# A change to a kernel

A Trainium2 kernel in raw Bass for eight cores. Each change is traced through the code before it is run; then its result is given, and at the end why.

## The inputs

From the reference program:

~~~python
D_MODEL = 1024
BATCH = 8
SEQ = 2048
DEPTH = 2
CTX_LEN = 256
GRID_W = 64
INNER = D_MODEL
HEAD_DIM = 64
A_WIDTH = INNER // 2
B_WIDTH = INNER - A_WIDTH
B_HEADS = B_WIDTH // HEAD_DIM
B_KV_HEADS = B_HEADS // 4
KV_WIDTH = B_KV_HEADS * HEAD_DIM
CONV_WIDTH = 31
Q_BLOCK = 128
ROPE_THETA = 10000.0
C_WIDTH = INNER // 2
C_GROUPS = 4
C_GROUP_DIM = C_WIDTH // C_GROUPS
D_WIDTH = INNER - C_WIDTH
D_HEADS = D_WIDTH // HEAD_DIM
NA_ROWS = 8
NA_COLS = 16
EPS = 1e-6
NEG_INF = -1e30
N_AB = (DEPTH + 1) // 2
N_CD = DEPTH // 2
AB_Q_OFF = 2 * A_WIDTH
AB_K_OFF = AB_Q_OFF + B_WIDTH
AB_V_OFF = AB_K_OFF + KV_WIDTH
AB_Z_OFF = AB_V_OFF + KV_WIDTH
AB_IN = AB_Z_OFF + INNER
CD_Q_OFF = C_WIDTH
CD_K_OFF = CD_Q_OFF + D_WIDTH
CD_V_OFF = CD_K_OFF + D_WIDTH
CD_Z_OFF = CD_V_OFF + D_WIDTH
CD_IN = CD_Z_OFF + INNER
def setup_inputs(seed: int = 0) -> dict:
    key = jax.random.key(seed)
    ks = iter(jax.random.split(key, 32))
    nrm = lambda shape, s: jax.random.normal(next(ks), shape, jnp.float32) * s
    gain = lambda shape: 1.0 + nrm(shape, 0.05)
    return {
        "x": nrm((BATCH, SEQ, D_MODEL), 1.0),
        "c": nrm((BATCH, D_MODEL), 1.0),
        "ctx": nrm((BATCH, CTX_LEN, D_MODEL), 1.0),
        "c_ctx": nrm((D_MODEL,), 1.0),
        "ab_w_ada": nrm((N_AB, D_MODEL, 3 * D_MODEL), 0.5 * D_MODEL ** -0.5),
        "ab_b_ada": nrm((N_AB, 3 * D_MODEL), 0.01),
        "ab_norm_g": gain((N_AB, D_MODEL)),
        "ab_w_in": nrm((N_AB, D_MODEL, AB_IN), D_MODEL ** -0.5),
        "ab_conv_w": nrm((N_AB, CONV_WIDTH, A_WIDTH), CONV_WIDTH ** -0.5),
        "ab_conv_b": nrm((N_AB, A_WIDTH), 0.01),
        "ab_ln_g": gain((N_AB, A_WIDTH)),
        "ab_ln_b": nrm((N_AB, A_WIDTH), 0.01),
        "ab_q_norm_g": gain((N_AB, HEAD_DIM)),
        "ab_k_norm_g": gain((N_AB, HEAD_DIM)),
        "ab_w_out": nrm((N_AB, INNER, D_MODEL), INNER ** -0.5),
        "cd_w_ada": nrm((N_CD, D_MODEL, 3 * D_MODEL), 0.5 * D_MODEL ** -0.5),
        "cd_b_ada": nrm((N_CD, 3 * D_MODEL), 0.01),
        "cd_norm_g": gain((N_CD, D_MODEL)),
        "cd_w_in": nrm((N_CD, D_MODEL, CD_IN), D_MODEL ** -0.5),
        "cd_w_fourier": nrm((N_CD, C_GROUPS, C_GROUP_DIM, C_GROUP_DIM), C_GROUP_DIM ** -0.5),
        "cd_rpb": nrm((N_CD, D_HEADS, 2 * NA_ROWS - 1, 2 * NA_COLS - 1), 0.1),
        "cd_w_out": nrm((N_CD, INNER, D_MODEL), INNER ** -0.5),
        "final_norm_g": gain((D_MODEL,)),
    }
~~~

## The kernel

This version passes the check below. Parts that the changes do not touch are left out, as marked.

~~~python
import numpy as np
from contextlib import ExitStack
import ml_dtypes
import concourse.bass as bass
import concourse.mybir as mybir
from concourse.bass_utils import run_bass_kernel_spmd
F32 = mybir.dt.float32
BF16 = mybir.dt.bfloat16
AF = mybir.ActivationFunctionType
ALU = mybir.AluOpType
AX = mybir.AxisListType
D = 1024
S = 2048
LC = 256
T = S + LC
NT = 18
NTL = 16
KC = 8
# ... lines 19 to 22 left out
BLOCKS = [(0, 512), (512, 512), (1024, 512), (1536, 512), (2048, 256)]
# ... lines 24 to 31 left out
    def alloc(self, free_shape, dtype):
        n = int(np.prod(free_shape))
        sz = 4 if dtype == F32 else 2
        self.off = (self.off + 63) // 64 * 64
        nb = n * sz
        assert self.off + nb <= self.n, (self.off, nb, self.n)
        v = self.t[:, self.off // 2:(self.off + nb) // 2]
        self.off += nb
        if dtype == F32:
            v = v.bitcast(F32)
        if len(free_shape) == 2:
            v = v.rearrange("p (a b) -> p a b", a=free_shape[0])
        elif len(free_shape) == 3:
            v = v.rearrange("p (a b c) -> p a b c", a=free_shape[0], b=free_shape[1])
        return v
class Own:
    def __init__(self, sem):
        self.sem = sem
# ... lines 50 to 54 left out
V_CB, V_LNG, V_LNB = 48, 52, 56
V_GQ, V_GK = 92, 94
NV = 96
# ... lines 58 to 94 left out
def build():
    nc = bass.Bass("TRN2", target_bir_lowering=False)
    stack = ExitStack()
    def din(name, shape, dt=F32):
        return nc.dram_tensor(name, list(shape), dt, kind="ExternalInput").ap()
    def sb(name, shape, dt):
        return stack.enter_context(nc.sbuf_tensor(name, list(shape), dt))
    def sem(name):
        return stack.enter_context(nc.semaphore(name))
# ... lines 104 to 112 left out
    w_ada_d = [din("w_ada0", [D, 3072]), din("w_ada1", [D, 3072])]
# ... lines 114 to 125 left out
    xs1 = nc.dram_tensor("xs1", [S, D], F32, kind="Internal").ap()
# ... lines 127 to 129 left out
    YT = sb("YT", [128, KC, T], BF16)
# ... lines 131 to 133 left out
    XTB = sb("XTB", [128, 2 * D], F32)
    XT = [XTB[:, 0:D], XTB[:, D:2 * D]]
    VT = sb("VT", [128, NV], F32)
# ... lines 137 to 139 left out
    identb = sb("identb", [128, 128], BF16)
# ... lines 141 to 148 left out
    RS = sb("RS", [128, NT], F32)
    SC32 = sb("SC32", [128, 16], F32)
    SCB = sb("SCB", [128, KC, 2], BF16)
# ... lines 152 to 155 left out
    AR = Arena(ARt, AR_BYTES)
    PSt = [stack.enter_context(nc.psum_tensor(f"PS{i}", [128, 1024], F32)) for i in range(4)]
    def bank(i):
        return PSt[i // 2][:, (i % 2) * 512:(i % 2 + 1) * 512]
    def bankb(i):
        return bank(i).bitcast(BF16)
# ... lines 162 to 174 left out
    def wload(pool, Wt, s, src, c0, n, d0=0):
        pool.dma_start(out=Wt[:, :, d0:d0 + n],
                       in_=src.rearrange("(k q) n -> q k n", q=128)[:, :, c0:c0 + n]).then_inc(s, 16)
# ... lines 178 to 183 left out
    VA0 = AR.alloc([NT, 192], BF16)
# ... lines 185 to 189 left out
    AR.off = a_qt
    ROWS32 = AR.alloc([3, D], F32)
    VL = AR.alloc([128], F32)
    AR.off = a_temps
    XEXTRA = [AR.alloc([D], F32), AR.alloc([D], F32)]
    AR.off = a_temps + 14 * 1024
    GBC = AR.alloc([D], F32)
    YTf = YT[:].rearrange("p c t -> p (c t)")
    SLOT = [YTf[:, 4096 * i:4096 * (i + 1)].rearrange("p (k n) -> p k n", k=KC) for i in range(4)]
    SCR = YTf[:, 16384:18432].rearrange("p (a b) -> p a b", a=16)
    S0X = YTf[:, 0:2048].bitcast(F32)
    A0X = YTf[:, 2048:4096].bitcast(F32)
    HB0 = [YTf[:, 12288:13312], YTf[:, 13312:14336]]
# ... lines 203 to 214 stand in the diff
    ar_pe, ar_b, ar_t, ar_st = sem("row_products"), sem("row_bias_landed"), sem("rows_done"), sem("rows_stored")
# ... lines 216 to 223 stand in the diff
            xt_at[ph, t] = xt_count[xslot(ph, t)]
    def xsrc(l, t):
        if l == 0:
# ... lines 227 to 238 stand in the diff
        if t > 0:
            act.wait_ge(nm_sq, t)
        act.activation(NJUNK[:], xn0(t), AF.Square, accum_out=SS[:, t:t + 1]).then_inc(nm_sq, 1)
    def act_ht(act, n, t):
        act.wait_ge(nm_tr, n + 1)
        bk = 5 if n < NT else 7
        act.activation(HT[:, :, t * 128:(t + 1) * 128], bankb(bk).rearrange("p (k q) -> p k q", k=KC), AF.Copy).then_inc(nm_ev, 1)
    def pool_rstd(pool, n, t):
        pool.wait_ge(nm_sq, n + 1)
        pool.tensor_scalar(MSQ[:, t:t + 1], SS[:, t:t + 1], 1.0 / D, EPS, op0=ALU.mult, op1=ALU.add).then_inc(nm_ms, 1)
        pool.wait_ge(nm_ms, n + 1)
        pool.tensor_tensor(RS[:, t:t + 1], MSQ[:, t:t + 1], NHB[:, 0:1], op=ALU.pow).then_inc(nm_rs, 1)
    def dve_modulate0(dve, t):
        dve.wait_ge(nm_rs, t + 1)
        if t == 0:
            dve.wait_ge(ad_s, 6)
            dve.wait_ge(ad_pe, 8)
        dve.scalar_tensor_tensor(xn0(t), xn0(t), RS[:, t:t + 1], A0[wsel(t)], op0=ALU.mult, op1=ALU.mult).then_inc(nm_t, 1)
        dve.wait_ge(nm_t, t + 1)
        if t >= 2:
            dve.wait_ge(nm_tr, t - 1)
        dve.tensor_tensor(HB0[t % 2], xn0(t), S0[wsel(t)], op=ALU.add).then_inc(nm_hb, 1)
    def pe_transpose0(pe, t):
        pe.wait_ge(nm_hb, t + 1)
# ... lines 263 to 266 left out
        m.then_inc(nm_tr, 1)
    def sp_setup(sp):
        sp.dma_start(out=ident32[:], in_=ident_d).then_inc(d_id, 16)
        sp.dma_start(out=VL[0:NV, :], in_=vecs).then_inc(d_vl, 16)
        sp.dma_start(out=ROWS32[0:1], in_=ada0_rows_d.rearrange("(o r) n -> o r n", o=1)).then_inc(d_rw, 16)
        for t in range(4):
            sp_x0(sp, t)
        sp.dma_start(out=MASK32[:], in_=mask32_d).then_inc(d_cw4, 16)
        sp.dma_start(out=W4T[:], in_=conv_w4_d).then_inc(d_cw4, 16)
    def pool_setup(pool):
        pool.memset(NHB[:], -0.5).then_inc(su_pool, 1)
        for i in range(4):
            pool.dma_start(out=SLOT[i], in_=w_ada_d[0].rearrange("(k q) n -> q k n", q=128)[:, :, i * 512:(i + 1) * 512]).then_inc(d_ss[i], 16)
# ... lines 280 to 282 left out
        for c0, c1 in ((0, 15), (2063, 2078), (2334, 2352)):
            pool.memset(GLB[:, :, c0:c1], 0.0).then_inc(cv_z, 1)
        pool.memset(VA0, 1.0).then_inc(cv_z, 1)
# ... lines 286 to 292 stand in the diff
        pe.wait_ge(d_id, 16)
        pe.wait_ge(d_vl, 16)
        pe.transpose(bank(0)[:, 0:NV], VL[0:NV, :], ident32[0:NV, 0:NV]).then_inc(su_pe, 1)
        pe.wait_ge(d_rw, 16)
# ... lines 297 to 301 left out
        for blk in range(4):
            row = ROWS32[0:1, blk // 2, (blk % 2) * 512:(blk % 2 + 1) * 512]
            for w in range(2):
# ... lines 305 to 309 left out
                for k in range(KC):
                    m = pe.matmul(bank(blk + 4 * w), SCR[:, w * 8 + k, :], SLOT[blk][:, k, :], start=False, stop=(k == KC - 1))
                m.then_inc(ad_pe, 1)
# ... lines 313 to 315 left out
    def dve_setup(dve):
# ... lines 317 to 324 left out
        dve.tensor_copy(identb[:], ident32[:]).then_inc(su_dve, 1)
        dve.wait_ge(su_pe, 1)
        dve.tensor_copy(VT[:], bank(0)[:, 0:NV]).then_inc(su_dve, 1)
        dve.wait_ge(su_act, 1)
        dve.tensor_copy(SCB[:, :, 0], SC32[:, 0:8])
        dve.tensor_copy(SCB[:, :, 1], SC32[:, 8:16]).then_inc(su_dve, 1)
        dve.tensor_copy(SCR, SC32[:, 0:16].unsqueeze(2).broadcast_to([128, 16, 128])).then_inc(su_dve, 1)
        def scale(w, half):
            dve.wait_ge(ad_pe, 5 + 2 * half + w)
            sl = slice(half * 512, (half + 1) * 512)
            dve.scalar_tensor_tensor(A0[w][:, sl], bank(2 + half + 4 * w), 1.0, GBC[:, sl], op0=ALU.add, op1=ALU.mult).then_inc(ad_a, 1)
# ... lines 336 to 341 left out
        scale(1, 1)
        for t in range(1, 4):
            dve_modulate0(dve, t)
    def act_setup(act):
        act.preload_act_table_set('silu_and_others')
        act.wait_ge(su_dve, 4)
        act.activation(SC32[:], VT[:, 0:16], AF.Silu).then_inc(su_act, 1)
        def shift(w, half):
            act.wait_ge(ad_pe, 1 + 2 * half + w)
# ... lines 351 to 354 left out
        for t in range(4):
            act_square0(act, t)
            if t == 1:
                shift(0, 0)
                shift(1, 0)
# ... lines 360 to 376 stand in the diff
            sp.wait_ge(ar_t, ROW_T[r - 1])
# ... lines 378 to 394 stand in the diff
        dve.wait_ge(ar_b, ROW_B[r])
        if r > 0:
            dve.wait_ge(ar_st, 16 * r)
        dve.tensor_tensor(ROWT[0:2, :], bank(7)[0:2, :], BROW[0:2, :], op=ALU.add).then_inc(ar_t, 1)
        if r in (4, 5):
            dve.wait_ge(ar_t, ROW_T[r] - 1)
            dve.scalar_tensor_tensor(ROWT[0:2, :], ROWT[0:2, :], 1.0, GROW[0:2, :], op0=ALU.add, op1=ALU.mult).then_inc(ar_t, 1)
# ... lines 402 to 406 left out
    px_free, px_out, pv_pe, pv_act = sem("qk_psum_read"), sem("qk_ready"), sem("v_projected"), sem("v_copied")
    AR.off = a_temps
# ... lines 409 to 412 left out
    T1s = [AR.alloc([512], F32), AR.alloc([512], F32)]
    WKV = AR.alloc([KC, 256], BF16)
    AR.off = a_temps
# ... lines 416 to 423 stand in the diff
    SWAP = [i ^ 1 for i in range(32)]
    def pool_l0(pool):
# ... lines 426 to 434 stand in the diff
        wload(pool, W1, d_w1, w_in_d[1], 0, 512)
        pool.wait_ge(cv_x4[0], 1024)
# ... lines 437 to 451 stand in the diff
            cc, (c0, cn, blocks) = h // 2, HALVES[h % 2]
            if h >= 2:
                sp.wait_ge(cv_tap, 5 * (cc - 1) + (2 if h % 2 == 0 else 5))
            for sh in range(4):
                for g in range(4):
                    sp.dma_start(out=X4s[h % 2][32 * sh:32 * (sh + 1), g, 0:cn],
                                 in_=GLB[32 * g:32 * (g + 1), cc, c0 + sh:c0 + sh + cn]).then_inc(cv_x4[h % 2], 16)
    def pe_l0(pe):
# ... lines 460 to 465 left out
        for b, (b0, bn) in enumerate(BLOCKS):
            for cc in range(4):
                n = 4 * b + cc
                if cc == 0:
                    pe.wait_ge(nm_ev, min(4 * b + 4, NT))
# ... lines 471 to 475 left out
                for k in range(KC):
                    m = pe.matmul(bank(0)[:, 0:bn], W0[:, k, 512 + cc * 128:512 + (cc + 1) * 128], HT[:, k, b0:b0 + bn],
# ... lines 478 to 481 left out
                for k in range(KC):
                    m = pe.matmul(bank(1)[:, 0:bn], W0[:, k, cc * 128:(cc + 1) * 128], HT[:, k, b0:b0 + bn],
                                  start=(k == 0), stop=(k == KC - 1))
# ... lines 485 to 490 stand in the diff
                q = 5 * b + i
                if b == 0 and i == 1:
                    pe.wait_ge(d_w1, w1_at['q0'])
                if q >= 3:
                    pe.wait_ge(px_free, q - 2)
                for k in range(KC):
                    w = WKV[:, k, 0:128] if i == 0 else W1[:, k, (i - 1) * 128:i * 128]
                    m = pe.matmul(bank(2 + q % 3)[:, 0:bn], w, HT[:, k, b0:b0 + bn], start=(k == 0), stop=(k == KC - 1))
                m.then_inc(px_pe, 1)
                if i >= 1:
# ... lines 501 to 515 stand in the diff
            act.wait_ge(px_pe, q + 1)
            if q >= 2:
                act.wait_ge(px_ms, q - 1)
            act.activation(SQs[q % 2][:, 0:n], bank(2 + q % 3)[:, 0:n], AF.Square).then_inc(px_sq, 1)
        def rstd(q):
# ... lines 521 to 524 left out
            act.activation(RRs[q % 2][:, 0:n], bank(6)[:, 0:n], AF.Ln, bias=EPSC[:]).then_inc(px_ln, 1)
            act.wait_ge(px_ln, q + 1)
            act.activation(RRs[q % 2][:, 0:n], RRs[q % 2][:, 0:n], AF.Exp, scale=-0.5).then_inc(px_r, 1)
        for b, (b0, bn) in enumerate(BLOCKS):
            act.preload_act_table_set('sigmoid_and_others')
            for cc in range(4):
                n = 4 * b + cc
                act.wait_ge(cv_ag, n + 1)
                if n >= 2:
# ... lines 534 to 541 stand in the diff
            for i in range(5):
                squares(5 * b + i)
                if i >= 1:
# ... lines 545 to 549 left out
            act.activation(VA0[:, b0 // 128:b0 // 128 + nt].rearrange("p t (c d) -> p t c d", d=64)[:, :, 0:3:2, :],
                           bank(7)[:, 0:bn].rearrange("p (t c d) -> p t c d", t=nt, c=2), AF.Copy).then_inc(pv_act, 1)
            rstd(5 * b + 4)
    def dve_l0(dve):
        dve.wait_ge(cv_z, 3)
        def rotate(q):
            b, i = q // 5, q % 5
            b0, bn = BLOCKS[b]
# ... lines 558 to 561 left out
            k = o_dve(dve.scalar_tensor_tensor(T1, X, VT[:, g:g + 1], COS[:, b0:b0 + bn], op0=ALU.mult, op1=ALU.mult))
            dve.wait_ge(o_dve.sem, k)
            dve.scalar_tensor_tensor(XS, XS, VT[:, g + 1:g + 2], SIN[:, b0:b0 + bn], op0=ALU.mult, op1=ALU.mult).then_inc(px_free, 1)
            dve.wait_ge(px_free, q + 1)
            k = o_dve(dve.tensor_tensor(T1, T1, XS, op=ALU.add))
            dve.wait_ge(o_dve.sem, k)
            dve.wait_ge(px_r, q + 1)
            out = KT[:, b0:b0 + bn] if i == 0 else QT[:, i - 1, b0:b0 + bn]
            dve.tensor_tensor(out, T1, RRs[q % 2][:, 0:bn], op=ALU.mult).then_inc(px_out, 1)
            dve.wait_ge(px_out, q + 1)
        for b, (b0, bn) in enumerate(BLOCKS):
            pos = 15 + b0 if b0 < S else 2078
            for cc in range(4):
                n = 4 * b + cc
                if 4 * b + 4 + cc < NT:
                    dve_modulate0(dve, 4 * b + 4 + cc)
# ... lines 578 to 590 stand in the diff
    at_s, at_e, at_v, at_d, at_r, at_y = (sem("scores_done"), sem("exp_done"), sem("values_done"), sem("denominators"), sem("recips"),
                                          sem("y_written"))
    AR.off = 0
    PTs = [AR.alloc([2, 512], BF16) for _ in range(3)]
    DEN = AR.alloc([512], F32)
    UNITS = []
    for b in range(4):
        UNITS += [(b, 0), (b, 1), (4, b), (b, 2), (b, 3)]
    STEPS0 = []
    for u, (b, p) in enumerate(UNITS):
        keys = list(range(NT)) if b < 4 else [16, 17]
# ... lines 602 to 607 stand in the diff
            q0, qn = BLOCKS[b]
            if n == 0:
                pe.wait_ge(px_out, 25)
                pe.wait_ge(cv_glu, 20)
                pe.wait_ge(pv_act, 5)
                pe.wait_ge(nm_ev, NT)
# ... lines 614 to 619 left out
        def values(n):
            u, b, p, kt, first, last = STEPS0[n]
            q0, qn = BLOCKS[b]
            pe.wait_ge(at_e, n + 1)
            if first and u >= 2:
                pe.wait_ge(at_y, u - 1)
            for h in range(2):
                pe.matmul(bank(4 + u % 2)[64 * h:64 * (h + 1), 0:qn], VA0[:, kt, 128 * h:128 * h + 64], PTs[n % 3][:, h, 0:qn],
                          start=first, stop=last)
            if first and u >= 1:
                pe.wait_ge(at_d, u)
            for h in range(2):
                m = pe.matmul(bank(6)[64 * h:64 * (h + 1), 0:qn], VA0[:, kt, 64:128], PTs[n % 3][:, h, 0:qn],
                              start=first, stop=last)
            m.then_inc(at_v, 1)
        def taps(i, r):
            cc, hf, b = TAPJOBS[i]
# ... lines 637 to 640 left out
            if r == 0:
                pe.wait_ge(cv_x4[hf], 256 * (cc + 1))
# ... lines 643 to 659 left out
    def act_attn(act):
        act.preload_act_table_set('natural_log_exp_and_others')
        for n, (u, b, p, kt, first, last) in enumerate(STEPS0):
# ... lines 663 to 666 left out
            act.activation(PTs[n % 3][:, :, 0:qn], PSt[n % 2][:, :].rearrange("p (a n) -> p a n", a=2)[:, :, 0:qn],
                           AF.Exp, scale=0.125).then_inc(at_e, 1)
    def dve_attn(dve):
        def divide(u):
            b, p = UNITS[u]
            q0, qn = BLOCKS[b]
            dve.wait_ge(at_v, unit_end[u])
            if u > 0:
                dve.wait_ge(at_y, u)
# ... lines 676 to 679 left out
            dve.tensor_tensor(YT[:, 4 + p, q0:q0 + qn], bank(4 + u % 2)[:, 0:qn], DEN[:, 0:qn], op=ALU.mult).then_inc(at_y, 1)
        def tap_out(i):
            cc, hf, b = TAPJOBS[i]
            b0, bn = BLOCKS[b]
            dve.wait_ge(cv_tap, i + 1)
            dve.tensor_scalar(YT[:, cc, b0:b0 + bn], bank(7)[:, 0:bn], VT[:, V_CB + cc:V_CB + cc + 1], None, op0=ALU.add).then_inc(cv_out, 1)
        ends = {n: u for u, n in unit_end.items()}
        for n in range(1, len(STEPS0) + 1):
            if n in ends:
                divide(ends[n])
            if n - 1 in tap_at:
                tap_out(tap_at[n - 1])
    ln_sq, ln_mean, ln_var, ln_m2, ln_mn = sem("ln_squares"), sem("ln_mean"), sem("ln_meansq"), sem("ln_m2"), sem("ln_mn")
    ln_ve, ln_lg, ln_r = sem("ln_var"), sem("ln_log"), sem("ln_rstd")
    lz_pe, lz_act, lp_c, lp_t, lp_si, lp_y, lb_y = (sem("lz_projected"), sem("lz_silu"), sem("ln_centred"), sem("ln_scaled"), sem("ln_silu"),
                                                    sem("ln_out"), sem("attn_gated"))
# ... lines 696 to 702 stand in the diff
    LT1 = [AR.alloc([512], F32), AR.alloc([512], F32)]
    HB1a = AR.alloc([D], BF16)
    LSQa = AR.alloc([4, 512], BF16)
    assert AR.off <= a_glu
    AR.off = a_glu
    WO = AR.alloc([KC, D], BF16)
    M2 = AR.alloc([512], F32)
    assert AR.off <= a_temps
    AR.off = a_temps
# ... lines 712 to 718 stand in the diff
        sp.wait_ge(cv_tap, 20)
        sp.wait_ge(ar_st, 128)
        for w in range(2):
# ... lines 722 to 735 stand in the diff
        for t in range(NT):
            if t == 16:
                pool.wait_ge(lz_pe, 40)
                wload(pool, W0, d_fz, w_in_d[1], 2048, 512, 512)
                wload(pool, W0, d_w0, w_in_d[1], 1536, 512)
            pool_rstd(pool, NT + t, t)
    def pe_out0(pe):
        def stats(b):
            b0, bn = BLOCKS[b]
            if b > 0:
                pe.wait_ge(ln_mn, b)
            else:
                pe.wait_ge(at_e, len(STEPS0))
                pe.wait_ge(cv_out, 20)
            for cc in range(4):
                m = pe.matmul(bank(0)[:, 0:bn], ONESM[:], YT[:, cc, b0:b0 + bn], start=(cc == 0), stop=(cc == 3))
            m.then_inc(ln_mean, 1)
            pe.wait_ge(ln_sq, b + 1)
            if b > 0:
                pe.wait_ge(ln_ve, b)
            for cc in range(4):
                m = pe.matmul(bank(1)[:, 0:bn], ONESM[:], LSQ[b % 2][:, cc, 0:bn], start=(cc == 0), stop=(cc == 3))
# ... lines 758 to 764 stand in the diff
                m = pe.matmul(bank(2 + u % 2)[:, 0:bn], W0[:, k, c * 128:(c + 1) * 128], HT[:, k, b0:b0 + bn],
                              start=(k == 0), stop=(k == KC - 1))
            m.then_inc(lz_pe, 1)
        def project(t):
            b = t // 4
            if t == 4 * b:
                pe.wait_ge(lp_y, 4 * (b + 1))
                pe.wait_ge(lb_y, 4 * (b + 1))
            if t == 0:
                pe.wait_ge(d_wo, 16)
                pe.wait_ge(at_y, len(UNITS))
            for half in range(2):
# ... lines 777 to 779 left out
                for k in range(KC):
                    m = pe.matmul(bank(4 + u % 3), YT[:, k, t * 128:(t + 1) * 128], WO[:, k, half * 512:(half + 1) * 512],
                                  start=(k == 0), stop=(k == KC - 1))
                m.then_inc(lo_pe, 1)
        def turn(t):
# ... lines 785 to 810 stand in the diff
            if b >= 2:
                act.wait_ge(ln_var, b - 1)
            for cc in range(4):
                i = act.activation(LSQ[b % 2][:, cc, 0:bn], YT[:, cc, b0:b0 + bn], AF.Square)
            i.then_inc(ln_sq, 1)
        def stats(b):
            b0, bn = BLOCKS[b]
            act.wait_ge(ln_mean, b + 1)
            if b >= 1:
                act.wait_ge(ln_ve, b)
            act.activation(M2[:, 0:bn], bank(0)[:, 0:bn], AF.Square).then_inc(ln_m2, 1)
            if b >= 2:
                act.wait_ge(lp_y, 4 * (b - 1))
            act.activation(MNs[b % 2][:, 0:bn], bank(0)[:, 0:bn], AF.Copy).then_inc(ln_mn, 1)
            act.preload_act_table_set('natural_log_exp_and_others')
            act.wait_ge(ln_ve, b + 1)
            act.activation(VEs[b % 2][:, 0:bn], VEs[b % 2][:, 0:bn], AF.Ln).then_inc(ln_lg, 1)
            act.wait_ge(ln_lg, b + 1)
# ... lines 829 to 848 stand in the diff
            act.activation(NJUNK[:], LXN[t % 2], AF.Square, accum_out=SS[:, t:t + 1]).then_inc(nm_sq, 1)
        act.wait_ge(cv_out, 20)
        squares(0)
        stats(0)
        for b in range(5):
# ... lines 854 to 875 stand in the diff
            dve.wait_ge(ln_var, b + 1)
            dve.wait_ge(ln_m2, b + 1)
            if b >= 2:
                dve.wait_ge(lp_y, 4 * (b - 1))
            dve.scalar_tensor_tensor(VEs[b % 2][:, 0:bn], bank(1)[:, 0:bn], EPS, M2[:, 0:bn], op0=ALU.add, op1=ALU.subtract).then_inc(ln_ve, 1)
        def centre(b, c):
            b0, bn = BLOCKS[b]
            w = 4 * b + c
            if w >= 2:
                dve.wait_ge(lp_y, w - 1)
            if c == 0:
                dve.wait_ge(ln_mn, b + 1)
                dve.wait_ge(ln_r, b + 1)
            dve.tensor_tensor(LT1[w % 2][:, 0:bn], YT[:, c, b0:b0 + bn], MNs[b % 2][:, 0:bn], op=ALU.subtract).then_inc(lp_c, 1)
            dve.wait_ge(lp_c, w + 1)
            dve.tensor_tensor(LT1[w % 2][:, 0:bn], LT1[w % 2][:, 0:bn], VEs[b % 2][:, 0:bn], op=ALU.mult).then_inc(lp_t, 1)
# ... lines 892 to 905 stand in the diff
                dve.wait_ge(d_st[t % 2], 16 * min(t // 2, 8))
            for half in range(2):
                u = 2 * t + half
                sl = slice(half * 512, (half + 1) * 512)
# ... lines 910 to 944 stand in the diff
        modulate1(17)
    d_fg = sem("fg_landed")
# ... lines 947 to 949 left out
    XN = [AR.alloc([D], F32) for _ in range(4)]
    OTMP = AR.alloc([D], F32)
    FG = AR.alloc([D], F32)
    OJUNK = AR.alloc([D], BF16)
    XT3 = [XT[0], XT[1], AR.alloc([D], F32)]
    def sp_out1(sp):
        sp.dma_start(out=FG, in_=fg_d.partition_broadcast(128)).then_inc(d_fg, 16)
        def xload(t):
            if t >= 3:
                sp.wait_ge(po_xn, 2 * (t - 2))
            sp.dma_start(out=XT3[t % 3], in_=xsrc(1, t)).then_inc(d_x[t % 3], 16)
        def store(t):
            sp.wait_ge(po_y, t + 1)
            sp.dma_start(out=out_d[t * 128:(t + 1) * 128, :], in_=XN[t % 4]).then_inc(d_st[t % 4], 16)
# ... lines 964 to 971 left out
        for i in range(4):
            sp.wait_ge(d_st[i], st_before(NTL, i))
    def st_before(t, i):
        return 16 * ((8 if i < 2 else 0) + len([u for u in range(t) if u % 4 == i]))
    def pool_out1(pool):
        for t in range(NTL):
            pool.wait_ge(po_ms, t + 1)
            pool.tensor_tensor(RS[:, t:t + 1], MSQ[:, t:t + 1], NHB[:, 0:1], op=ALU.pow).then_inc(po_rs, 1)
# ... lines 980 to 990 left out
    def dve_out1(dve):
        def tail(t):
            dve.wait_ge(po_sq, t + 1)
            dve.tensor_scalar(MSQ[:, t:t + 1], SS[:, t:t + 1], 1.0 / D, EPS, op0=ALU.mult, op1=ALU.add).then_inc(po_ms, 1)
# ... lines 995 to 997 left out
            dve.scalar_tensor_tensor(XN[t % 4], XN[t % 4], RS[:, t:t + 1], FG, op0=ALU.mult, op1=ALU.mult).then_inc(po_y, 1)
        dve.wait_ge(d_g1, 16)
        for t in range(NTL):
            dve.wait_ge(d_x[t % 3], xt_at['out1', t])
            if t >= 4:
                dve.wait_ge(d_st[t % 4], st_before(t, t % 4))
            for half in range(2):
                u = 2 * t + half
                sl = slice(half * 512, (half + 1) * 512)
                dve.wait_ge(po_pe, u + 1)
                dve.tensor_tensor(OTMP[:, sl], bank(2 * (t % 2) + half), GATE[:, 0, sl], op=ALU.mult).then_inc(po_t, 1)
                dve.wait_ge(po_t, u + 1)
                dve.tensor_tensor(XN[t % 4][:, sl], OTMP[:, sl], XT3[t % 3][:, sl], op=ALU.add).then_inc(po_xn, 1)
# ... lines 1011 to 1050 left out
        sp.dma_start(out=GATE[:, 0, :], in_=ada_rows[0, 3072:4096].partition_broadcast(128)).then_inc(d_g1, 16)
        sp.dma_start(out=TAB, in_=dft_d.rearrange("p (a l n) -> p a l n", a=4, l=4)).then_inc(d_tab, 16)
        sp.dma_start(out=SGN[0:2], in_=sgn_d.rearrange("p (a n) -> p a n", a=2)).then_inc(d_tab, 16)
        sp.dma_start(out=FN, in_=nyq_d).then_inc(d_tab, 16)
# ... lines 1055 to 1131 left out
    def act_four(act):
# ... lines 1133 to 1135 left out
        act.activation(MIXN, bank(1), AF.Copy, scale=-1.0).then_inc(fg_act, 1)
# ... lines 1137 to 1144 left out
        def silu(n):
# ... lines 1146 to 1149 left out
            act.activation(SZF[g % 2][:, b * 512:(b + 1) * 512], bank(6 + n % 2), AF.Silu).then_inc(fz_act, 1)
# ... lines 1151 to 1166 left out
    def dve_four(dve):
        for a, c0 in ((0, 2047), (1, 1023)):
            dve.tensor_copy(HTR[:, :, a, :], HT[:, :, c0:c0 - 512:-1]).then_inc(ff_rev, 1)
        for lt in range(4):
            FC, FL = FCs[lt % 2], FLs[lt % 2]
            b0 = 4 * (lt % 2)
            if lt >= 2:
                dve.wait_ge(ff_l2, 4 * (lt - 1))
            for i in range(2):
                dve.wait_ge(ff_act, 2 * lt + i + 1)
                dve.wait_ge(ff_pe, 4 * lt + 2 + i + 1)
                dve.tensor_tensor(FL[:, 2 * i, :], FC[:, i, :], bank(b0 + 1 + i), op=ALU.add).then_inc(ff_l1, 1)
                dve.tensor_tensor(FL[:, 2 * i + 1, :], FC[:, i, :], bank(b0 + 1 + i), op=ALU.subtract).then_inc(ff_l1, 1)
            dve.wait_ge(ff_l1, 4 * lt + 4)
            dve.tensor_tensor(FO[:, 0, lt, :], FL[:, 0, :], FL[:, 2, :], op=ALU.add).then_inc(ff_l2, 1)
            dve.tensor_tensor(FO[:, 1, lt, :], FL[:, 0, :], FL[:, 2, :], op=ALU.subtract).then_inc(ff_l2, 1)
            dve.tensor_tensor(FO[:, 2, lt, :], FL[:, 1, :], FL[:, 3, :], op=ALU.add).then_inc(ff_l2, 1)
            dve.tensor_tensor(FO[:, 3, lt, :], FL[:, 1, :], FL[:, 3, :], op=ALU.subtract).then_inc(ff_l2, 1)
        def gate(v):
            g, par = v // 2, v % 2
            SZ = SZF[g % 2]
            dve.wait_ge(fw_pe, 2 * v + 1)
            dve.wait_ge(fz_act, 4 * (g + 1))
            dve.tensor_tensor(YT[:, g, par:1024:2], bank(4), SZ[:, par:1024:2], op=ALU.mult).then_inc(fy, 1)
            hi, lo = (2046, 1022) if par == 0 else (2047, 1023)
            dve.wait_ge(fw_pe, 2 * v + 2)
            dve.tensor_tensor(YT[:, g, hi:lo:-2], bank(5), SZ[:, hi:lo:-2], op=ALU.mult).then_inc(fy, 1)
# ... lines 1194 to 1247 left out
    def na_weights(pool, hg):
        Wn, c0 = W_of(hg)
# ... lines 1250 to 1252 left out
    def pool_na(pool):
        def bias(hg):
# ... lines 1255 to 1261 left out
        pool.wait_ge(nv_pe, NT)
# ... lines 1263 to 1271 left out
    def pe_na(pe):
# ... lines 1273 to 1282 left out
        def fill(f):
            kind, hg, b = FILLS[f]
            Wn, c0 = W_of(hg)
# ... lines 1286 to 1314 left out
        def values(n):
            hg, G, p, pack = STEPS[n]
            u = 4 * hg + G
            if p == 0 and u > 0:
                pe.wait_ge(no_a, u)
                pe.wait_ge(no_d, u)
            if p >= 2:
                pe.wait_ge(ne_m, biased[n])
            else:
                pe.wait_ge(ne_a, n + 1)
            for c, (j, i0, ni, s0, o) in enumerate(pack):
                q0 = (i0 - 4 * G) * 128
                last = p == LASTP and c == len(pack) - 1
                for h in range(2):
                    m = pe.matmul(bank(4 + h)[:, q0:q0 + ni * 128], VA[:, j, hg, 64 * h:64 * h + 128], PT[n % 3][:, h, o * 128:(o + ni) * 128],
                                  start=(p == 0), stop=last, skip_group_check=True)
            m.then_inc(np_pe, 1)
# ... lines 1332 to 1342 left out
    def act_na(act):
# ... lines 1344 to 1352 left out
        def from_fill(f):
# ... lines 1354 to 1360 left out
            elif kind == 'z':
# ... lines 1362 to 1364 left out
                act.activation(NTH, bank(6 + f % 2), AF.Tanh, scale=0.5).then_inc(nt_a, 1)
# ... lines 1366 to 1389 left out
    def dve_na(dve):
# ... lines 1391 to 1396 left out
        def from_fill(f):
            kind, hg, b = FILLS[f]
            t0, tn = BLOCKS[b]
            if kind == 'q':
# ... lines 1401 to 1403 left out
                dve.tensor_scalar(QBs[hg % 2][:, t0:t0 + tn], bank(6 + f % 2)[:, 0:tn], 0.125, None, op0=ALU.mult).then_inc(nq_d, 1)
            elif kind == 'z':
# ... lines 1406 to 1408 left out
                dve.scalar_tensor_tensor(NSZ[(nth_of(f) - 1) % 2], NTH, 1.0, bank(6 + f % 2), op0=ALU.add, op1=ALU.mult).then_inc(nz_d, 1)
# ... lines 1410 to 1418 left out
        def finish(u):
# ... lines 1420 to 1422 left out
            dve.tensor_tensor(NSZ[u % 2], NSZ[u % 2], ND, op=ALU.mult).then_inc(no_g, 1)
            dve.wait_ge(no_g, u + 1)
            dve.tensor_tensor(YT[:, 4 + hg, G * 512:(G + 1) * 512], NO, NSZ[u % 2], op=ALU.mult).then_inc(no_n, 1)
# ... lines 1426 to 1505 left out
def _consts():
# ... lines 1507 to 1521 left out
    for trig in range(2):
        for par in range(2):
            k = 2 * np.arange(512)[None, :] + par
            ph = ((l * k) % S).astype(np.float64) * (2 * np.pi / S)
# ... lines 1526 to 1605 left out
~~~

## The check

Each version is built for the chip and then run in the instruction-level simulator with its race detector on. The run must end, and the outputs must be finite and agree with the reference within bounds. A version can fail by a data race, a semaphore race, a deadlock, NaN or inf, wrong values, a read of memory that it has not written, or a refusal by the build. The simulator fills memory that was never written with NaN and refuses most reads of bytes that still belong to an earlier tile.

## Change 1, to the kernel above

~~~diff
--- before.py
+++ after.py
@@ -203,12 +203,13 @@
     GROW = YTf[:, 14336:15360].bitcast(F32)
     ROWT = YTf[:, 16384:17408].bitcast(F32)
     BROW = YTf[:, 17408:18432].bitcast(F32)
+    XS2 = [YTf[:, 8192:10240].bitcast(F32), YTf[:, 10240:12288].bitcast(F32)]
     A0 = [GATE[:, 0, :], A0X]
     S0 = [GATE[:, 1, :], S0X]
     d_x = [sem(f"xt{i}_landed") for i in range(4)]
     d_st = [sem(f"store{i}") for i in range(4)]
     d_ss = [sem(f"shift_scale{i}_landed") for i in range(4)]
-    d_rw, d_ar = sem("rows32_landed"), [sem("ada_slot0_landed"), sem("ada_slot1_landed")]
+    d_rw, d_ar = sem("rows32_landed"), sem("ada_slot_landed")
     ad_pe, ad_s, ad_a, ad_g = sem("ada0_products"), sem("ada0_shift_out"), sem("ada0_scale_out"), sem("ada0_gain")
     nm_sq, nm_ms, nm_rs, nm_t, nm_hb = sem("norm_squares"), sem("norm_meansq"), sem("norm_rstd"), sem("norm_scaled"), sem("norm_h")
     nm_tr, nm_ev = sem("norm_transposed"), sem("ht_written")
@@ -216,8 +217,8 @@
     xt_at, xt_count = {}, [0, 0, 0, 0]
     def xslot(ph, t):
         if ph == 'norm0':
-            return t if t < 4 else t % 2
-        return t % 2 if ph == 'out0' else t % 3
+            return t % 4
+        return t % 4 if ph == 'out0' else t % 3
     for ph, n in (('norm0', NT), ('out0', NT), ('out1', NTL)):
         for t in range(n):
             xt_count[xslot(ph, t)] += 16
@@ -227,12 +228,16 @@
             return x[t * 128:(t + 1) * 128, :] if t < NTL else ctx[(t - NTL) * 128:(t - NTL + 1) * 128, :]
         return xs1[t * 128:(t + 1) * 128, :]
     def xn0(t):
-        return XEXTRA[t - 2] if t in (2, 3) else XT[t % 2]
+        if t % 4 < 2:
+            return XT[t % 4]
+        return XEXTRA[t - 2] if t < 4 else XS2[t % 4 - 2]
     def wsel(t):
         return 0 if t < NTL else 1
     def sp_x0(sp, t):
-        if t >= 4:
-            sp.wait_ge(nm_hb, t - 1 if t >= 6 else t - 3)
+        if t in (6, 7):
+            sp.wait_ge(ad_pe, 8)
+        elif t >= 4:
+            sp.wait_ge(nm_hb, t - 3)
         sp.dma_start(out=xn0(t), in_=xsrc(0, t)).then_inc(d_x[xslot('norm0', t)], 16)
     def act_square0(act, t):
         act.wait_ge(d_x[xslot('norm0', t)], xt_at['norm0', t])
@@ -286,7 +291,6 @@
         for t in range(4):
             pool_rstd(pool, t, t)
         pool_row_load(pool, 0)
-        pool_row_load(pool, 1)
         pool.dma_start(out=CCSC[:], in_=ccsc_d).then_inc(d_c16, 16)
         pool.dma_start(out=WC[:], in_=w_four_d.rearrange("g m e -> m g e")).then_inc(d_c16, 16)
     def pe_setup(pe):
@@ -360,17 +364,17 @@
         shift(0, 1)
         shift(1, 1)
         for t in range(4):
-            if t == 3:
-                act_square0(act, 4)
+            if t >= 2:
+                act_square0(act, t + 2)
             act_ht(act, t, t)
     def pool_row_load(pool, r):
         if r < 2:
             pool.wait_ge(ad_pe, 8)
         else:
-            pool.wait_ge(ar_pe, r - 1)
+            pool.wait_ge(ar_pe, r)
         l, c0 = (0, 2048 + 512 * r) if r < 2 else (1, 512 * (r - 2))
-        pool.dma_start(out=SLOT[1 + r % 2], in_=w_ada_d[l].rearrange("(k q) n -> q k n", q=128)[:, :, c0:c0 + 512]).then_inc(d_ar[r % 2], 16)
-    def sp_row(sp, r):
+        pool.dma_start(out=SLOT[1], in_=w_ada_d[l].rearrange("(k q) n -> q k n", q=128)[:, :, c0:c0 + 512]).then_inc(d_ar, 16)
+    def sp_row_bias(sp, r):
         if r == 0:
             sp.wait_ge(ad_pe, 8)
         else:
@@ -378,17 +382,18 @@
         sp.dma_start(out=BROW[0:2, :], in_=rows_b_d[r]).then_inc(ar_b, 16)
         if r in (4, 5):
             sp.dma_start(out=GROW[0:2, :], in_=rows_g_d[r - 4]).then_inc(ar_b, 16)
+    def sp_row(sp, r):
         sp.wait_ge(ar_t, ROW_T[r])
         sp.dma_start(out=ada_rows[:, r * 512:(r + 1) * 512], in_=ROWT[0:2, :]).then_inc(ar_st, 16)
     ROW_T = [1, 2, 3, 4, 6, 8, 9, 10]
     ROW_B = [16, 32, 48, 64, 96, 128, 144, 160]
     def pe_row(pe, r):
-        pe.wait_ge(d_ar[r % 2], 16 * (r // 2 + 1))
+        pe.wait_ge(d_ar, 16 * (r + 1))
         pe.wait_ge(pv_act, r // 2 + 1)
         if r >= 1:
             pe.wait_ge(ar_t, ROW_T[r - 1])
         for k in range(KC):
-            m = pe.matmul(bank(7)[0:2, :], SCB[:, k, :], SLOT[1 + r % 2][:, k, :], start=(k == 0), stop=(k == KC - 1))
+            m = pe.matmul(bank(7)[0:2, :], SCB[:, k, :], SLOT[1][:, k, :], start=(k == 0), stop=(k == KC - 1))
         m.then_inc(ar_pe, 1)
     def dve_row(dve, r):
         dve.wait_ge(ar_pe, r + 1)
@@ -416,8 +421,6 @@
     X4s = [AR.alloc([4, 1324], BF16), AR.alloc([4, 1324], BF16)]
     HALVES = [(0, 1052, [0, 1]), (1024, 1323, [2, 3, 4])]
     TAPJOBS = [(cc, hf, b) for cc in range(4) for hf in range(2) for b in HALVES[hf][2]]
-    tap_part = {24 + 2 * (4 * i + r): (i, r) for i in range(len(TAPJOBS)) for r in range(4)}
-    tap_at = {n: i for n, (i, r) in tap_part.items() if r == 3}
     WQ = XTB[:].bitcast(BF16).rearrange("p (a c) -> p a c", c=32)
     W4 = W4T[:]
     OUTB = [(0, 512), (512, 512), (1024, 512), (1536, 512), (2063, 256)]
@@ -426,9 +429,10 @@
         for b in range(4):
             for t in range(KB[b + 1][0], KB[b + 1][0] + KB[b + 1][1]):
                 pool_rstd(pool, t, t)
-            if b < 3:
-                pool_row_load(pool, 2 * b + 2)
-                pool_row_load(pool, 2 * b + 3)
+            if b >= 1:
+                pool_row_load(pool, 2 * b - 1)
+                pool_row_load(pool, 2 * b)
+        pool_row_load(pool, 7)
         pool.wait_ge(cv_av, 20)
         wload(pool, W0, d_w0, w_in_d[0], 1792, 1024)
         pool.wait_ge(px_pe, 25)
@@ -437,15 +441,20 @@
         pool.wait_ge(cv_x4[1], 1024)
         pool.dma_start(out=WO, in_=w_out_d[0].rearrange("(k q) n -> q k n", q=128)).then_inc(d_wo, 16)
     def sp_l0(sp):
-        sp_x0(sp, 4)
-        sp_x0(sp, 5)
         sp.dma_start(out=COS, in_=rope_d[0]).then_inc(d_rope, 16)
         sp.dma_start(out=SIN, in_=rope_d[1]).then_inc(d_rope, 16)
-        for b in range(4):
-            for t in range(4 * b + 6, min(4 * b + 10, NT)):
-                sp_x0(sp, t)
-            sp_row(sp, 2 * b)
-            sp_row(sp, 2 * b + 1)
+        for t in range(4, 8):
+            sp_x0(sp, t)
+        sp_row_bias(sp, 0)
+        for b in range(5):
+            for cc in range(4):
+                t = 4 * b + 8 + cc
+                if t < NT:
+                    sp_x0(sp, t)
+                if b >= 1 and cc in (0, 3):
+                    sp_row(sp, 2 * b - 2 + cc // 3)
+                    if (b, cc) != (4, 3):
+                        sp_row_bias(sp, 2 * b - 1 + cc // 3)
         sp.wait_ge(cv_glu, 20)
         sp.wait_ge(px_out, 25)
         for h in range(8):
@@ -485,6 +494,8 @@
                 m.then_inc(cv_av, 1)
                 if 4 * b + 4 + cc < NT:
                     pe_transpose0(pe, 4 * b + 4 + cc)
+                if b >= 1 and cc in (0, 3):
+                    pe_row(pe, 2 * b - 2 + cc // 3)
             if b == 0:
                 pe.wait_ge(d_kv, 16)
             for i in range(5):
@@ -501,15 +512,13 @@
                     meansq(q - 1)
             if b > 0:
                 pe.wait_ge(ar_t, ROW_T[2 * b - 1])
+                pe.wait_ge(pv_act, b)
             for j in range(bn // 128):
                 for k in range(KC):
                     m = pe.matmul(bank(7)[:, j * 128:(j + 1) * 128], HT[:, k, b0 + j * 128:b0 + (j + 1) * 128], WKV[:, k, 128:256],
                                   start=(k == 0), stop=(k == KC - 1))
             m.then_inc(pv_pe, 1)
             meansq(5 * b + 4)
-            if b < 4:
-                pe_row(pe, 2 * b)
-                pe_row(pe, 2 * b + 1)
     def act_l0(act):
         def squares(q):
             n = BLOCKS[q // 5][1]
@@ -534,8 +543,8 @@
                     act.wait_ge(cv_glu, n - 1)
                 act.activation(SIGs[n % 2][:, 0:bn], bank(0)[:, 0:bn], AF.Sigmoid).then_inc(cv_sg, 1)
                 t = 4 * b + 4 + cc
-                if t + 1 < NT:
-                    act_square0(act, t + 1)
+                if t + 2 < NT:
+                    act_square0(act, t + 2)
                 if t < NT:
                     act_ht(act, t, t)
             act.preload_act_table_set('natural_log_exp_and_others')
@@ -578,13 +587,12 @@
                 dve.wait_ge(cv_sg, n + 1)
                 dve.wait_ge(cv_av, n + 1)
                 dve.tensor_tensor(GLB[:, cc, pos:pos + bn], bank(1)[:, 0:bn], SIGs[n % 2][:, 0:bn], op=ALU.mult).then_inc(cv_glu, 1)
+                if b >= 1 and cc in (0, 3):
+                    dve_row(dve, 2 * b - 2 + cc // 3)
             if b == 0:
                 dve.wait_ge(d_rope, 32)
             for i in range(5):
                 rotate(5 * b + i)
-            if b < 4:
-                dve_row(dve, 2 * b)
-                dve_row(dve, 2 * b + 1)
         dve.wait_ge(d_cw4, 32)
         dve.tensor_tensor(WQ, MASK32[:].unsqueeze(1).broadcast_to([128, 128, 32]), W4.unsqueeze(2).broadcast_to([128, 128, 32]),
                           op=ALU.mult).then_inc(cv_wq, 1)
@@ -602,6 +610,15 @@
         for kt in keys:
             STEPS0.append((u, b, p, kt, kt == keys[0], kt == keys[-1]))
     unit_end = {st[0]: n + 1 for n, st in enumerate(STEPS0)}
+    tap_part, step = {}, 20
+    for i in range(len(TAPJOBS)):
+        for r in range(4):
+            tap_part[step] = (i, r)
+            step += 3
+        done = step - 3
+        step = max([step] + [e + 7 for e in unit_end.values() if done - 4 <= e <= done + 1])
+    tap_at = {n: i for n, (i, r) in tap_part.items() if r == 3}
+    assert max(tap_part) < len(STEPS0) - 4
     def pe_attn(pe):
         def scores(n):
             u, b, p, kt, first, last = STEPS0[n]
@@ -696,7 +713,9 @@
     lo_pe, lo_t, lo_x, d_bc = sem("l0_out_projected"), sem("l0_out_gated"), sem("l0_out_xn"), sem("ada_broadcast")
     AR.off = 0
     LXN = [AR.alloc([D], F32), AR.alloc([D], F32)]
-    LSZ = [AR.alloc([4, 512], F32), AR.alloc([4, 512], F32)]
+    LSZ = [AR.alloc([512], F32), AR.alloc([512], F32)]
+    XB = [XT[0], XT[1], AR.alloc([D], F32), AR.alloc([D], F32)]
+    HB1c = AR.alloc([D], BF16)
     BSZ = [AR.alloc([512], F32), AR.alloc([512], F32)]
     VEs = [AR.alloc([512], F32), AR.alloc([512], F32)]
     MNs = [AR.alloc([512], F32), AR.alloc([512], F32)]
@@ -712,7 +731,7 @@
     A1 = AR.alloc([2, D], F32)
     S1 = AR.alloc([2, D], F32)
     LSQ = [LSQa, AR.alloc([4, 512], BF16)]
-    HB1 = [HB1a, AR.alloc([D], BF16)]
+    HB1 = [HB1a, AR.alloc([D], BF16), HB1c]
     AR.off = 0
     d_wo, d_fz, d_g1 = sem("w_out0_landed"), sem("four_z_weights_landed"), sem("gate1_landed")
     def sp_out0(sp):
@@ -722,14 +741,21 @@
             sp.dma_start(out=S1[:, w, :], in_=ada_rows[w, 1024:2048].partition_broadcast(128)).then_inc(d_bc, 16)
             sp.dma_start(out=A1[:, w, :], in_=ada_rows[w, 2048:3072].partition_broadcast(128)).then_inc(d_bc, 16)
             sp.dma_start(out=GATE[:, w, :], in_=ada_rows[w, 0:1024].partition_broadcast(128)).then_inc(d_bc, 16)
-        for t in range(NT):
-            if t >= 2:
-                sp.wait_ge(nm_hb, NT + t - 1)
-            sp.dma_start(out=XT[t % 2], in_=xsrc(0, t)).then_inc(d_x[t % 2], 16)
-            if 1 <= t <= NTL:
-                u = t - 1
-                sp.wait_ge(lo_x, 2 * (u + 1))
-                sp.dma_start(out=xs1[u * 128:(u + 1) * 128, :], in_=LXN[u % 2]).then_inc(d_st[u % 2], 16)
+        def load(t):
+            if t >= 4:
+                sp.wait_ge(nm_hb, NT + t - 3)
+            sp.dma_start(out=XB[t % 4], in_=xsrc(0, t)).then_inc(d_x[t % 4], 16)
+        load(0)
+        load(1)
+        sp.wait_ge(at_y, len(UNITS))
+        load(2)
+        load(3)
+        for t in range(NTL):
+            sp.wait_ge(lo_x, 2 * (t + 1))
+            sp.dma_start(out=xs1[t * 128:(t + 1) * 128, :], in_=LXN[t % 2]).then_inc(d_st[t % 2], 16)
+            if 3 <= t < NT - 1:
+                load(t + 1)
+        load(17)
         sp.wait_ge(d_st[0], 16 * 8)
         sp.wait_ge(d_st[1], 16 * 8)
     def pool_out0(pool):
@@ -758,7 +784,7 @@
             m.then_inc(ln_var, 1)
         def gate(b, c):
             b0, bn = BLOCKS[b]
-            u = 8 * b + c
+            u = 8 * b + 2 * (c % 4) + c // 4
             if u >= 2:
                 pe.wait_ge(lz_act, u - 1)
             for k in range(KC):
@@ -785,26 +811,26 @@
             pe.wait_ge(nm_hb, NT + t + 1)
             pe.wait_ge(nm_ev, NT + t)
             for k in range(KC):
-                m = pe.transpose(bankb(7)[:, k * 128:(k + 1) * 128], HB1[t % 2][:, k * 128:(k + 1) * 128], identb[:])
+                m = pe.transpose(bankb(7)[:, k * 128:(k + 1) * 128], HB1[t % 3][:, k * 128:(k + 1) * 128], identb[:])
             m.then_inc(nm_tr, 1)
         stats(0)
         pe.wait_ge(d_w0, w0_at['z0'])
         for b in range(5):
             for j in range(4):
-                gate(b, 2 * j)
-                gate(b, 2 * j + 1)
+                gate(b, j)
+                gate(b, 4 + j)
                 t = 4 * (b - 1) + j
-                if t >= 2:
-                    turn(t - 2)
+                if t >= 3:
+                    turn(t - 3)
                 if t >= 0:
                     project(t)
-            if b + 1 < 5:
-                stats(b + 1)
+                if j == 1 and b + 1 < 5:
+                    stats(b + 1)
         for t in (16, 17):
-            turn(t - 2)
+            turn(t - 3)
             project(t)
-        turn(16)
-        turn(17)
+        for t in (15, 16, 17):
+            turn(t)
     def act_out0(act):
         def squares(b):
             b0, bn = BLOCKS[b]
@@ -829,20 +855,17 @@
             act.activation(VEs[b % 2][:, 0:bn], VEs[b % 2][:, 0:bn], AF.Exp, scale=-0.5).then_inc(ln_r, 1)
         def gate(b, c):
             b0, bn = BLOCKS[b]
-            u = 8 * b + c
-            act.wait_ge(lz_pe, u + 1)
-            if c < 4:
-                if b >= 2:
-                    act.wait_ge(lp_y, 4 * (b - 2) + c + 1)
-                act.activation(LSZ[b % 2][:, c, 0:bn], bank(2 + u % 2)[:, 0:bn], AF.Silu).then_inc(lz_act, 1)
-            else:
-                w = 4 * b + c - 4
-                if w >= 2:
-                    act.wait_ge(lb_y, w - 1)
-                act.activation(BSZ[w % 2][:, 0:bn], bank(2 + u % 2)[:, 0:bn], AF.Silu).then_inc(lz_act, 1)
-                act.wait_ge(lp_t, w + 1)
-                act.activation(LT1[w % 2][:, 0:bn], LT1[w % 2][:, 0:bn], AF.Silu, scale=VT[:, V_LNG + c - 4:V_LNG + c - 3],
-                               bias=VT[:, V_LNB + c - 4:V_LNB + c - 3]).then_inc(lp_si, 1)
+            w = 4 * b + c
+            act.wait_ge(lz_pe, 2 * w + 1)
+            if w >= 2:
+                act.wait_ge(lp_y, w - 1)
+                act.wait_ge(lb_y, w - 1)
+            act.activation(LSZ[w % 2][:, 0:bn], bank(2)[:, 0:bn], AF.Silu).then_inc(lz_act, 1)
+            act.wait_ge(lp_t, w + 1)
+            act.activation(LT1[w % 2][:, 0:bn], LT1[w % 2][:, 0:bn], AF.Silu, scale=VT[:, V_LNG + c:V_LNG + c + 1],
+                           bias=VT[:, V_LNB + c:V_LNB + c + 1]).then_inc(lp_si, 1)
+            act.wait_ge(lz_pe, 2 * w + 2)
+            act.activation(BSZ[w % 2][:, 0:bn], bank(3)[:, 0:bn], AF.Silu).then_inc(lz_act, 1)
         def square1(t):
             act.wait_ge(lo_x, 2 * (t + 1))
             act.wait_ge(nm_sq, NT + t)
@@ -854,22 +877,21 @@
             act.preload_act_table_set('silu_and_others')
             for j in range(4):
                 t = 4 * (b - 1) + j
-                gate(b, 2 * j)
+                gate(b, j)
+                if j == 0 and b + 1 < 5:
+                    squares(b + 1)
                 if t >= 1:
                     square1(t - 1)
-                gate(b, 2 * j + 1)
-                if j == 1 and b + 1 < 5:
-                    squares(b + 1)
-                if t >= 2:
-                    act_ht(act, NT + t - 2, t - 2)
-            if b + 1 < 5:
-                stats(b + 1)
+                if t >= 3:
+                    act_ht(act, NT + t - 3, t - 3)
+                if j == 3 and b + 1 < 5:
+                    stats(b + 1)
         for t in (16, 17):
             square1(t - 1)
-            act_ht(act, NT + t - 2, t - 2)
+            act_ht(act, NT + t - 3, t - 3)
         square1(17)
-        act_ht(act, NT + 16, 16)
-        act_ht(act, NT + 17, 17)
+        for t in (15, 16, 17):
+            act_ht(act, NT + t, t)
     def dve_out0(dve):
         def stats(b):
             b0, bn = BLOCKS[b]
@@ -892,14 +914,12 @@
         def gate(b, c):
             b0, bn = BLOCKS[b]
             w = 4 * b + c
-            dve.wait_ge(lz_act, 8 * b + 4 + c + 1)
+            dve.wait_ge(lz_act, 2 * w + 2)
             dve.tensor_tensor(YT[:, 4 + c, b0:b0 + bn], YT[:, 4 + c, b0:b0 + bn], BSZ[w % 2][:, 0:bn], op=ALU.mult).then_inc(lb_y, 1)
             dve.wait_ge(lp_si, w + 1)
-            dve.tensor_tensor(YT[:, c, b0:b0 + bn], LT1[w % 2][:, 0:bn], LSZ[b % 2][:, c, 0:bn], op=ALU.mult).then_inc(lp_y, 1)
-            if c + 2 < 4:
-                centre(b, c + 2)
+            dve.tensor_tensor(YT[:, c, b0:b0 + bn], LT1[w % 2][:, 0:bn], LSZ[w % 2][:, 0:bn], op=ALU.mult).then_inc(lp_y, 1)
         def residual(t):
-            dve.wait_ge(d_x[t % 2], xt_at['out0', t])
+            dve.wait_ge(d_x[t % 4], xt_at['out0', t])
             if t >= 2:
                 dve.wait_ge(nm_t, NT + t - 1)
                 dve.wait_ge(nm_sq, NT + t - 1)
@@ -910,35 +930,33 @@
                 dve.wait_ge(lo_pe, u + 1)
                 dve.tensor_tensor(LXN[t % 2][:, sl], bank(4 + u % 3), GATE[:, wsel(t), sl], op=ALU.mult).then_inc(lo_t, 1)
                 dve.wait_ge(lo_t, u + 1)
-                dve.tensor_tensor(LXN[t % 2][:, sl], LXN[t % 2][:, sl], XT[t % 2][:, sl], op=ALU.add).then_inc(lo_x, 1)
+                dve.tensor_tensor(LXN[t % 2][:, sl], LXN[t % 2][:, sl], XB[t % 4][:, sl], op=ALU.add).then_inc(lo_x, 1)
         def modulate1(t):
             dve.wait_ge(nm_rs, NT + t + 1)
             dve.wait_ge(lo_x, 2 * t + 2)
-            dve.scalar_tensor_tensor(XT[t % 2], LXN[t % 2], RS[:, t:t + 1], A1[:, wsel(t), :], op0=ALU.mult, op1=ALU.mult).then_inc(nm_t, 1)
+            dve.scalar_tensor_tensor(XB[t % 4], LXN[t % 2], RS[:, t:t + 1], A1[:, wsel(t), :], op0=ALU.mult, op1=ALU.mult).then_inc(nm_t, 1)
             dve.wait_ge(nm_t, NT + t + 1)
-            if t >= 2:
-                dve.wait_ge(nm_tr, NT + t - 1)
-            dve.tensor_tensor(HB1[t % 2], XT[t % 2], S1[:, wsel(t), :], op=ALU.add).then_inc(nm_hb, 1)
+            if t >= 3:
+                dve.wait_ge(nm_tr, NT + t - 2)
+            dve.tensor_tensor(HB1[t % 3], XB[t % 4], S1[:, wsel(t), :], op=ALU.add).then_inc(nm_hb, 1)
         dve.wait_ge(at_y, len(UNITS))
         dve.wait_ge(d_bc, 96)
         stats(0)
+        centre(0, 0)
         for b in range(5):
-            centre(b, 0)
-            centre(b, 1)
             for j in range(4):
                 t = 4 * (b - 1) + j
-                if j == 2:
-                    gate(b, 0)
-                    gate(b, 1)
-                if j == 3:
-                    gate(b, 2)
-                    gate(b, 3)
+                if j < 3:
+                    centre(b, j + 1)
+                gate(b, j)
                 if t >= 0:
                     residual(t)
+                if j == 2 and b + 1 < 5:
+                    stats(b + 1)
                 if t >= 1:
                     modulate1(t - 1)
-            if b + 1 < 5:
-                stats(b + 1)
+                if j == 3 and b + 1 < 5:
+                    centre(b + 1, 0)
         for t in (16, 17):
             residual(t)
             modulate1(t - 1)
~~~

### Trace

1. Inventory, in diff order.
- XS2 over YTf 8192:12288; `d_ar` becomes one semaphore.
- `xslot` is t%4 for norm0 and out0; `xn0` uses XT, XEXTRA, XS2; `sp_x0` has new waits.
- `pool_row_load(1)` leaves setup; ACT squares run one tile further ahead.
- Row jobs use SLOT[1] alone; `sp_row` is split into bias and store; rows run inside the cc loops at cc 0 and 3, from b=1.
- Tap steps get a new schedule.
- out0: LSZ shrinks, XB has four slots, HB1 three; gate order is interleaved; PE, ACT, DVE and SP loops are reordered.

2. XS2. SLOT[2] is YTf 8192:12288, so XS2 is exactly that slot. Its readers are the ada0 products, and `sp.wait_ge(ad_pe, 8)` covers tiles 6 and 7. Row weights no longer go to SLOT[2]. HB0 starts at 12288. Tile 10 waits nm_hb 7, so modulate(6) is over. YT is next written in attention, by the DVE, after every modulate. The two bitcasts are 1024 fp32 each.

3. Could tile 6's DMA help meet tile 2's `d_x[2] >= 16`? SP issues it after tile 5's wait nm_hb 2. modulate(0) waits `ad_s, 6` and reads all of S0, whose second half comes from `shift(0, 1)`; ACT reaches that after squares 0 to 3. shift's body is left out, but S0 cannot be whole sooner. Tile 2's wait is therefore past. Loads from tile 8 on wait nm_hb t-3, so the slot's previous tile is modulated. Counts in `xt_at` use the same `xslot`, so values agree.

4. Moved COS/SIN loads. They are issued before nm_hb 1 now. Their allocation is left out. Formerly they followed only nm_hb 2, when XEXTRA was live. Nothing printed puts them over a setup buffer.

5. Row 1's load: `if r < 2: pool.wait_ge(ad_pe, 8)` does not wait for row 0's product, yet both use SLOT[1]. Does anything else order it? Pool at b=1 first runs pool_rstd for tiles 8 to 11 (KB is left out; nm_sq counts and the four-tile blocks imply this). rstd(11) waits nm_sq 12. ACT issues square(11) at t=9, that is b=1, cc=1, after `act.wait_ge(cv_ag, n + 1)` with n=5. PE signals cv_ag 6 after pe_row(0), which it issued at b=1, cc=0. The Trainium skill's TensorE page says matmuls start and complete in program order, so row 0's reads are finished. The missing wait is supplied transitively. From r=2 on, ar_pe r is direct. d_ar loads never overlap, so 16*(r+1) is unambiguous.

6. Row circulation. b=1: pe_row(0) needs pv_act 1, then dve_row(0) needs ar_b 16 (bias(0) issued before the loop). SP: x0(12) on nm_hb 9, sp_row(0) on ar_t 1, bias(1) on ar_t 1. cc=3: pe_row(1) needs d_ar 32 and ar_t 1; dve_row(1) needs ar_b 32 and ar_st 16. v projection waits ar_t 2 and `pv_act, b`, so bank 7 is free.
- b=2: pool's row_load(2) held ar_pe 2 before rstd(12), and PE reaches row 1 without tile 12. x0(17) sits after sp_row(2), which needs dve_row(2) at b=2, cc=0; square(17) comes at cc=3.
- b=3: row_load(4) waits ar_pe 4 before rstd(16); row 3 needs no tile 16.
- Last: row_load(7) waits ar_pe 7, pe_row(7) at b=4, cc=3. SP skips bias 8 by `(b, cc) != (4, 3)`. v at b=4 waits ROW_T[7]=10.
No cycle appears. BROW is rewritten only after ar_t; ROWT after ar_st.

7. Squares ahead. Setup does 4 and 5, l0 starts with 6 and ends with 17 at t=15: no gap or repeat. Square(8) at b=0, cc=2 needs nm_hb 5, modulate(4) at cc=0.

8. Taps. STEPS0 has 16·18+4·2=296. Unit ends: 18, 36, 38, 56, 74, 92 and so on. Jobs start at 20, 32, then 45 (e=38), 57, 69, 81 (e=74), …, 241, 253; the last part is 262 < 292, so the assert holds. Does a reordering stall? For job 5, done is 90: tap_out at n=91 precedes divide at n=92, and it needs PE only through step 90. For job 1, done is 41: divide(2) at 38 comes first, and taps at 45 wait on it. PE's placement lines are left out; keys remain step numbers.

9. Arena. LXN 8K, LSZ 4K, XB 8K, HB1c 2K, BSZ, VEs, MNs, LT1 4K each, HB1a 2K, LSQa 4K: 44 KiB, against 46 before. Loads 2 and 3 write XB[2:4], over attention data, after `sp.wait_ge(at_y, len(UNITS))`. ACT's first LSQa write follows its last Exp, hence all scores. LSZ follows lz_pe 1, behind every values matmul on PE. HB1c is DVE-written after at_y.

10. out0 indices. PE u=8b+2j uses bank 2, 8b+2j+1 bank 3. ACT waits lz_pe 2w+1 and 2w+2 and reads those banks; DVE waits lz_act 2w+2. LSZ and BSZ reuse needs lp_y and lb_y w-1: tile w-2 done. HB1: t>=3 waits nm_tr NT+t-2, transpose t-3 done. XB: load t waits nm_hb NT+t-3, modulate1(t-4) done; load(4) follows store(3), and residual(4) is later than modulate1(0).

11. Suspicion: DVE stats(b+1) at j=2 waits ln_m2, which ACT makes at j=3. What must ACT finish first? gate(b,3): lp_t from centre(b,3), issued at DVE j=2 before stats; lp_y 4b+2 from gate(b,1). square1(t-1): residual(t-1) at j=2, also before stats. act_ht(t-3): turn(t-3) at PE j=3 needs modulate1(t-3), done at DVE j=1. PE stats(b+1) at j=1 needs ln_sq from ACT j=0. All are supplied, so ACT arrives. Then ln_ve releases ACT, and centre(b+1,0) at j=3 gets ln_r.

12. Tail. PE: turn 13, project 16, turn 14, project 17, turns 15 to 17; ACT evacuates the same order; modulate1(17) needs turn(14). HT tile t-3 is overwritten only in a block whose gates PE finished. pool waits lz_pe 40, the full count. How the next phase separates from HB1c's last read is left out; dve_four reads HT with no wait of its own, which suggests a barrier, though no line shows it.

13. Weighing. No fault is established. The riskiest new access is row 1's DMA into SLOT[1], closed by `act.wait_ge(cv_ag, n + 1)` ahead of square(11) and pool_rstd(11). Next is the stats/m2 rendezvous, closed by the order centre(b,3), residual, stats. The forecast is a pass, with the remaining risk in omitted lines.

Verdict before the run: it passes the check (chance of passing: 82 in 100).

### Result

The version passed the check. It also gave the right result on a Trainium2 chip.

## Why change 1 passed

A near version deadlocked:

~~~text
DeadlockException: Deadlock detected!
simulate(): machine quiescent with 5 timeline(s) still parked — deadlock:
  Core 0: DVE waits for SP, SP waits for DVE.
  Core 0: DVE is stuck at I-10212 (EventSemaphore, just before kernel.py:402): row_bias_landed (Sem140) is 0 and must be >= 16. SP I-78 (DMACopy, kernel.py:382) would add 16, but comes 3 instructions after I-75, where SP is stuck; 9 more instructions would add to it.
  Core 0: SP is stuck at I-75 (EventSemaphore, just before kernel.py:241): norm_h (Sem136) is 9 and must be >= 10. DVE I-10218 (TensorTensor, kernel.py:265) would add 1, but comes 6 instructions after I-10212, where DVE is stuck; 26 more instructions would add to it.
[cut]
~~~

From that version to this one:

~~~diff
--- before.py
+++ after.py
@@ -375,5 +375,5 @@
         l, c0 = (0, 2048 + 512 * r) if r < 2 else (1, 512 * (r - 2))
         pool.dma_start(out=SLOT[1], in_=w_ada_d[l].rearrange("(k q) n -> q k n", q=128)[:, :, c0:c0 + 512]).then_inc(d_ar, 16)
-    def sp_row(sp, r):
+    def sp_row_bias(sp, r):
         if r == 0:
             sp.wait_ge(ad_pe, 8)
@@ -383,4 +383,5 @@
         if r in (4, 5):
             sp.dma_start(out=GROW[0:2, :], in_=rows_g_d[r - 4]).then_inc(ar_b, 16)
+    def sp_row(sp, r):
         sp.wait_ge(ar_t, ROW_T[r])
         sp.dma_start(out=ada_rows[:, r * 512:(r + 1) * 512], in_=ROWT[0:2, :]).then_inc(ar_st, 16)
@@ -445,4 +446,5 @@
         for t in range(4, 8):
             sp_x0(sp, t)
+        sp_row_bias(sp, 0)
         for b in range(5):
             for cc in range(4):
@@ -450,6 +452,8 @@
                 if t < NT:
                     sp_x0(sp, t)
-                if b >= 1 and cc in (1, 3):
-                    sp_row(sp, 2 * b - 2 + cc // 2)
+                if b >= 1 and cc in (0, 3):
+                    sp_row(sp, 2 * b - 2 + cc // 3)
+                    if (b, cc) != (4, 3):
+                        sp_row_bias(sp, 2 * b - 1 + cc // 3)
         sp.wait_ge(cv_glu, 20)
         sp.wait_ge(px_out, 25)
~~~

The delicate place is SP's order in `sp_l0`. At b=1, cc=0 the DVE runs modulate(8), bringing nm_hb to 9. Then `dve_row(dve, 2 * b - 2 + cc // 3)` with r=0 waits `ar_b` 16. modulate(9) comes only after that.

In the near version SP met the bias copy first inside `sp_row(0)` at b=1, cc=1, behind `sp_x0(13)`. Tile 13 waits `nm_hb, t - 3` = 10. The message shows exactly this: SP at I-75 with norm_h 9 of 10, the bias copy I-78 behind it, and the DVE at I-10212 with row_bias_landed 0, ahead of I-10218, which would raise norm_h.

Here `sp_row_bias(sp, 0)` stands before the loop and itself waits only for `ad_pe` 8; the loads ahead of it in `sp_l0` need at most `nm_hb` 2. Each later bias follows the previous row's store: bias(1) at b=1, cc=0, before `sp_x0(13)`; bias(2) at b=1, cc=3, before `sp_x0(16)`. With `cc in (0, 3)` SP's stores also fall in the same cc as the DVE's rows; that move alone would already have put row 0's bias copy ahead of `sp_x0(13)`. `sp_x0(12)` needs nm_hb 9 and `sp_x0(15)` needs 12, which modulate(8) and modulate(11) supply before rows 0 and 1.

The message bears out the rule: each queue stops at an unmet wait. The simulator passed this version, and a separate chip run gave the right result.

The trace in hindsight. The forecast was right. Step 6 decided it: its "bias(0) issued before the loop" is the line whose lack, with row 0 placed at cc=1 behind `sp_x0(13)`, deadlocked the near version, and its walk gives the waits nm_hb 9 and ar_t 1 correctly. Step 13 ranked row 1's DMA into SLOT[1] as riskiest; the near version broke at the bias order instead. Recounts of step 8 (296 steps, last part 262), step 9 (44 KiB against 46) and step 11 agree with the code.

Step 3 rested on the left-out body of `shift`, step 4 on the unseen place of COS and SIN, step 5 on KB, step 8 on PE's tap placement, and step 12 on an unseen separation before the next phase. The pass shows no fault there in the run; it does not show which line protects each.

To carry over. When a row job moves inside a loop that also loads tiles, walk both queues trip by trip: the copy that the DVE's row waits for must be issued before any SP wait on a tile that the DVE makes only after that row.
